# A change to a kernel

A Trainium2 kernel in Tile. Each change is traced through the code before it is run; then its result is given, and at the end why.

## The inputs

From the reference program:

~~~python
D_MODEL = 2048
BATCH = 1
SEQ = 256
DEPTH = 1
N_MIXERS = 4
GROUP_WIDTH = D_MODEL // N_MIXERS
N_HEADS_GLA = 4
N_HEADS_GDN = 4
N_POOL_GROUPS = 4
N_HEADS_FOX = 4
HEAD_DIM = GROUP_WIDTH // 4
GLA_KEY_DIM = HEAD_DIM // 2
GLA_GATE_RANK = 16
GLA_GATE_TAU = 16.0
GDN_CONV = 4
POOL_WINDOWS = (2, 4, 8, 16)
POOL_GROUP_DIM = GROUP_WIDTH // N_POOL_GROUPS
CHUNK = 64
FOX_BLOCK = 128
D_FF = 256 * int(math.ceil(8 * D_MODEL / 3 / 256))
FFN_CONV = 3
EPS = 1e-6
IN_SPLITS = (
    N_HEADS_GLA * GLA_KEY_DIM,
    N_HEADS_GLA * GLA_KEY_DIM,
    GROUP_WIDTH,
    GROUP_WIDTH,
    GLA_GATE_RANK,
    3 * GROUP_WIDTH,
    GROUP_WIDTH,
    N_HEADS_GDN,
    N_HEADS_GDN,
    GROUP_WIDTH,
    GROUP_WIDTH,
    GROUP_WIDTH,
    GROUP_WIDTH,
    N_HEADS_FOX,
)
IN_WIDTH = sum(IN_SPLITS)
SPLIT_IDX = tuple(sum(IN_SPLITS[:i + 1]) for i in range(len(IN_SPLITS) - 1))
HEAD_DIM_2 = 64
NSA_HEADS = 16
NSA_KV_HEADS = 2
NSA_HPG = NSA_HEADS // NSA_KV_HEADS
NEG = -1e30
def setup_inputs(seed=0):
    out = dict(first_inputs(seed))
    for name, value in second_inputs(seed + 1).items():
        if name != "x":
            out[name + "_2"] = value
    return out
def setup_inputs(seed=0):
    import zlib
    import numpy as np
    out = dict(_drawn_inputs(seed))
    spreads = {}
    factors = {'gla_w_lr': 3.4,
     'gla_b_lr': 8.0,
     'gla_norm': 4.491,
     'gdn_a_log': 6.163,
     'gdn_norm': 5.134,
     'pool_scale': 3.726,
     'fox_f_bias': 116.848,
     'ffn_conv_b': 8.0,
     'attn_norm_2': 7.218,
     'cmp_pos_k_2': 8.0,
     'sinks_2': 38.136,
     'ffn_norm_2': 41.7,
     'final_norm_2': 22.082,
     'cmp_pos_v_2': 8.0}
    for name, (base, spread) in spreads.items():
        noise = np.random.default_rng([zlib.crc32(name.encode()), seed]).standard_normal(out[name].shape)
        drawn = base * np.exp(spread * noise) if base else spread * noise
        out[name] = jnp.asarray(drawn.astype(out[name].dtype))
    for name, factor in factors.items():
        out[name] = (out[name] * factor).astype(out[name].dtype)
    return out
~~~

## The kernel

This version passes the check below. Parts that the changes do not touch are left out, as marked.

~~~python
import math
from contextlib import ExitStack
import numpy as np
import concourse.bass as bass
import concourse.tile as tile
from concourse import mybir
F32 = mybir.dt.float32
F32R = mybir.dt.float32r
I32 = mybir.dt.int32
U32 = mybir.dt.uint32
AF = mybir.ActivationFunctionType
ALU = mybir.AluOpType
AX = mybir.AxisListType
PSUM = bass.MemoryType.PSUM
DRAM = bass.MemoryType.DRAM
P = 128
T = 256
D = 2048
KT = D // P
DFF = 5632
FFT = DFF // P
FFG = DFF // 512
EPS = 1e-6
NEG = -1e30
NE = 16384
VEC = {}
# ... lines 27 to 33 left out
NVEC = _o
CST = {}
# ... lines 36 to 40 left out
NCST = _o
CSF = {}
# ... lines 43 to 47 left out
NCSF = _o
def lay(w, kq=4):
    k, n = w.shape
    return np.ascontiguousarray(
        w.reshape(k // (P * kq), kq, P, n // 512, 512).transpose(3, 0, 2, 1, 4)
    ).reshape(n // 512, k // (P * kq), P, kq * 512)
def lay_small(w):
    return np.ascontiguousarray(w.reshape(4, 4, P, 128).transpose(0, 2, 1, 3)).reshape(4, P, 512)
def cols(v):
    return np.ascontiguousarray(v).reshape(-1, P).T
def rep(v):
    return np.broadcast_to(np.ascontiguousarray(v).reshape(1, -1), (P, v.size))
def constants():
# ... lines 61 to 63 left out
    parts = {
        "ident": (s == t).astype(f), "ones": np.ones((P, P), f), "triu": (s <= t).astype(f),
        "iota": np.broadcast_to(a[None, :].astype(f), (P, P)),
        "cv0": (s >= 16 * np.arange(7)[None] + 31).astype(f),
        "cv1": (s + 128 >= 16 * np.arange(15)[None] + 31).astype(f),
    }
    cst = np.concatenate([parts[n] for n, _ in _cst_names], axis=1)
    sol = []
    for lv in range(7):
# ... lines 73 to 75 left out
    pinv = [np.broadcast_to((f(1.0) / np.minimum(pos, w).astype(f))[None], (P, 16)) for w in (2, 4, 8, 16)]
    parts = {
        "negM": np.where(s <= t, f(0), f(NEG)), "negS": np.where(t < s, f(0), f(NEG)),
        "negF": np.where(t <= s, f(0), f(NEG)), "sol": np.concatenate(sol, axis=1),
        "pinv": np.concatenate(pinv, axis=1),
    }
    csf = np.concatenate([parts[n] for n, _ in _csf_names], axis=1)
    gm = []
    for lv in range(7):
# ... lines 85 to 97 left out
    oh[32, 1, (dist < 0) | (dist >= 128)] = NEG
    return cst.astype(f), csf.astype(f), csi, oh.reshape(33, 768)
def prep(i):
    f = np.float32
    out = {}
    out["x"] = np.ascontiguousarray(i["x"][0].T.reshape(KT, P, T).transpose(1, 0, 2)).reshape(P, KT * T)
    wm = i["w_mod"][0]
    out["wmod"] = np.ascontiguousarray(wm.T).reshape(96, P, D)
# ... lines 106 to 108 left out
    seg = {n: w[:, o[j]:o[j + 1]] for j, n in enumerate(
        ["gq", "gk", "gv", "gg", "lr", "qkv", "dg", "db", "da", "pu", "fq", "fk", "fv", "ff"])}
    out["win"] = lay(np.concatenate(
        [seg["qkv"], seg["gq"], seg["gk"], seg["gv"], seg["fq"], seg["fk"], seg["fv"], seg["pu"], seg["dg"], seg["gg"]],
        axis=1))
# ... lines 114 to 120 left out
    out["poolw"] = np.ascontiguousarray(i["pool_w"][0].transpose(1, 0, 2)).reshape(P, 512)
    out["wout"] = lay(i["w_out"][0])
    out["wg"] = lay(i["ffn_w_gate"][0])
    out["wu"] = lay(i["ffn_w_up"][0])
# ... lines 125 to 131 left out
    def pairs(q):
        return q.reshape(D, 2, 8, 64).transpose(0, 2, 1, 3).reshape(D, 1024)
    out["win2"] = lay(np.concatenate([kc, vc, ks, kw, pairs(w2[:, :1024]), pairs(w2[:, 1840:2864])], axis=1))
    out["wkb"] = lay_small(kb)
# ... lines 136 to 158 left out
    out["cst"], out["csf"], out["csi"], out["oh"] = constants()
    return {n: np.ascontiguousarray(a) for n, a in out.items()}
class Model:
    def __init__(self, tc, A, out, dbg=None):
        self.tc, self.nc, self.A, self.out = tc, tc.nc, A, out
        self.dbg = dbg
        self.es = ExitStack()
        self.n = 0
        self.bg = []
        self.rate, self.credit = 1, 0
        self.todo_h, self.after = [], []
        self.forder = False
        self.share, self.cnt = 3, 0
        pool = self.pool
        self.cp = pool("const", 1)
        self.wp = pool("weights", 2)
        self.xp = pool("resid", 1)
        self.dp = pool("scratch", 1, space=DRAM)
        self.pp = self.pool("psum", 8, space=PSUM)
        self.consts()
    def pool(self, name, bufs, es=None, **kw):
        return (es or self.es).enter_context(self.tc.tile_pool(name=name, bufs=bufs, **kw))
    def t(self, pool, shape, dt=F32, tag=None, bufs=None):
        self.n += 1
        kw = {}
        if bufs is not None:
            kw["bufs"] = bufs
        return pool.tile(list(shape), dt, name=f"t{self.n}", tag=tag or f"t{self.n}", **kw)
    def show(self, name, ap):
        if self.dbg is not None:
            self.dbg(self, name, ap)
    def consts(self):
        nc = self.nc
        self.X = self.t(self.xp, [P, KT, T], tag="A")
        xv = self.A["x"].rearrange("p (k t) -> p k t", k=KT)
        self.vec = self.t(self.cp, [P, NVEC])
        nc.scalar.dma_start(self.vec, self.A["vec"])
# ... lines 196 to 212 left out
        nc.vector.tensor_scalar_mul(self.nsink, self.v("sinks"), -1.0)
        self.mod = self.t(self.cp, [P, 96])
        self.am = self.t(self.cp, [P, 32])
    def v(self, name, j=0, n=None):
        o, w = VEC[name]
        return self.vec[:, o + j:o + j + (w if n is None else n)]
    def c(self, name):
        o, w = CST[name]
        return self.cst[:, o:o + w]
    def raw(self, ap, n=2048):
        r = self.t(self.wp, [P, 2048], F32, tag="raw", bufs=3)
        self.nc.sync.dma_start(r[:, :n], ap)
        return r
    def unit(self, ap, n=2048, half=1024):
        nc = self.nc
        self.credit += self.rate
        while self.credit >= 1:
            self.credit -= 1
            if self.bg:
                self.bg.pop(0)()
        r = self.raw(ap, n)
        parts = []
        for o in range(0, n, half):
            w = min(half, n - o)
            h = self.t(self.wp, [P, 1024], F32R, tag="wh", bufs=3)
            l = self.t(self.wp, [P, 1024], F32R, tag="wl", bufs=3)
            nc.scalar.activation(h[:, :w], r[:, o:o + w], AF.Copy)
            self.cnt += 1
            eng = nc.gpsimd if self.share and self.cnt % self.share == 0 else nc.vector
            eng.tensor_sub(l[:, :w], r[:, o:o + w], h[:, :w].bitcast(F32))
            parts.append((h, l))
        return parts
    @staticmethod
    def at(parts, o, w, half=1024):
        h, l = parts[o // half]
        o %= half
        return h[:, o:o + w], l[:, o:o + w]
    def mm3(self, ps, wh, wl, xh, xl, start, stop):
        mm = self.nc.tensor.matmul
        mm(ps, wh, xh, start=start, stop=False, skip_group_check=True)
        mm(ps, wh, xl, start=False, stop=False, skip_group_check=True)
        mm(ps, wl, xh, start=False, stop=stop, skip_group_check=True)
    def bank(self, main=False):
        return self.t(self.pp, [P, 512], F32, tag="main" if main else "bank", bufs=3 if main else 5)
    def banks(self):
        return [self.bank(True), self.bank(True)]
    def all_banks(self):
        return [self.bank(j < 3) for j in range(8)]
    def fm_part(self, bk, hl, XH, XL, kts, first, last, major=False):
        todo = [(j, kt, f) for j, kt in enumerate(kts) for f in range(4)]
        if major or last and not first and self.forder:
            todo.sort(key=lambda x: x[2])
        for j, kt, f in todo:
            self.mm3(bk[f // 2][:, (f % 2) * T:(f % 2) * T + T], *self.at(hl, j * 512 + f * P, P),
                     XH[:, kt], XL[:, kt], first and j == 0 and f % 2 == 0, last and j == len(kts) - 1)
    def small_part(self, ps, hl, XH, XL, kts, first, last):
        for j, kt in enumerate(kts):
            self.mm3(ps, *self.at(hl, j * P, P), XH[:, kt], XL[:, kt], first and j == 0, last and j == len(kts) - 1)
    def tm_part(self, bk, hl, XH, XL, kts, first, last, major=False, n=512):
        todo = [(j, kt, tt) for j, kt in enumerate(kts) for tt in range(2)]
        if major:
            todo.sort(key=lambda x: x[2])
        for j, kt, tt in todo:
            h, l = self.at(hl, j * n, n, 2 * n)
            ts_ = slice(tt * P, tt * P + P)
            self.mm3(bk[tt][:, :n], XH[:, kt, ts_], XL[:, kt, ts_], h, l,
                     first and j == 0, last and j == len(kts) - 1)
    def fm_group(self, wap, XH, XL, nq=4):
        bk = self.banks()
        for q in range(nq):
            self.next_h()
            self.fm_part(bk, self.unit(wap[q]), XH, XL, range(4 * q, 4 * q + 4), q == 0, q == nq - 1)
        return bk
    def tm_group(self, wap, XH, XL, n=512):
        bk = self.banks()
        for q in range(4):
            self.tm_part(bk, self.unit(wap[q], 4 * n, 2 * n), XH, XL, range(4 * q, 4 * q + 4), q == 0, q == 3, n=n)
        return bk
    def rsqrt(self, out, ps, scale):
        nc = self.nc
        nc.scalar.activation(out, ps, AF.Ln, bias=self.eps, scale=scale)
        nc.scalar.activation(out, out, AF.Exp, scale=-0.5)
    def warm(self, src):
        w = self.t(self.hp, [P, 1], tag="warm", bufs=2)
        self.nc.scalar.activation(w, src, AF.Abs)
        self.nc.scalar.activation(w, w, AF.Ln, bias=1.0)
    def split(self, h, l, src):
        self.nc.scalar.activation(h, src, AF.Copy)
        self.nc.vector.tensor_sub(l, src, h.bitcast(F32))
    def colsum(self, acc, n, *more):
        ps = self.bank()
        for i, a in enumerate((acc,) + more):
            self.nc.tensor.matmul(ps[:, :n], self.ones, a, start=i == 0, stop=i == len(more))
        return ps[:, :n]
    def log1p(self, pool, e, shape, tag):
        nc = self.nc
        s = self.t(pool, shape, tag=tag + "s")
        z = self.t(pool, shape, tag=tag + "z")
        q = self.t(pool, shape, tag=tag + "q")
        nc.vector.tensor_scalar_add(q, e, 2.0)
        nc.vector.reciprocal(q, q)
# ... lines 314 to 316 left out
        for k in (13, 11, 9, 7, 5, 3):
            nc.vector.scalar_tensor_tensor(q, q, 1.0 / k, z, ALU.add, ALU.mult)
        nc.vector.scalar_tensor_tensor(q, q, 1.0, s, ALU.add, ALU.mult)
        nc.vector.tensor_scalar_mul(q, q, 2.0)
        return q
    def gemv(self, f):
        nc = self.nc
        two = self.t(self.gp, [P, 1], tag="gtwo")
        for q in range(2):
            s = slice(1024 * q, 1024 * q + 1024)
            r = self.t(self.gp, [P, 1024], F32, tag="graw")
            if self.after:
                nc.vector.tensor_copy(r[:, 0:1], self.after.pop())
            self.gq.dma_start(r, self.A["wmod"][f, :, s])
            init, dst = (self.v("bmod", f, 1), two) if q == 0 else (two, self.mod[:, f:f + 1])
            nc.vector.tensor_tensor_reduce(r, r, self.cb[:, s], 1.0, init, ALU.mult, ALU.add, dst)
    def make_h(self, k, rstd, mul, add=None):
        nc = self.nc
        h = self.t(self.hp, [P, T], tag="hraw", bufs=2)
        nc.vector.scalar_tensor_tensor(h, self.X[:, k], mul, rstd, ALU.mult, ALU.mult)
        if add is None:
            nc.scalar.activation(self.XH[:, k], h, AF.Copy)
            nc.vector.tensor_sub(self.XL[:, k], h, self.XH[:, k].bitcast(F32))
        else:
            nc.scalar.activation(self.XH[:, k], h, AF.Identity, bias=add)
            nc.vector.scalar_tensor_tensor(self.XL[:, k], h, add, self.XH[:, k].bitcast(F32), ALU.add, ALU.subtract)
    def plan_h(self, rstd, mul, add=None):
        self.forder = False
        self.todo_h = [lambda q=q: [self.make_h(k, rstd, mul(k), add(k) if add else None) for k in range(4 * q, 4 * q + 4)]
                       for q in range(4)]
    def next_h(self):
        if self.todo_h:
            self.todo_h.pop(0)()
    def new_h(self):
        self.XH = self.t(self.hp, [P, KT, T], F32R, tag="XH")
        self.XL = self.t(self.hp, [P, KT, T], F32R, tag="XL")
    def sumsq(self, acc, k, scale=1.0, keep=None):
        nc = self.nc
        if keep is not None:
            s = self.t(keep, [P, T], tag="sqk", bufs=8)
            nc.scalar.activation(s, self.X[:, k], AF.Square, scale=scale)
            return s
        if k == 0:
            nc.scalar.activation(acc, self.X[:, k], AF.Square, scale=scale)
        else:
            s = self.t(self.hp, [P, T], tag="hraw", bufs=2)
            nc.scalar.activation(s, self.X[:, k], AF.Square, scale=scale)
            nc.vector.tensor_add(acc, acc, s)
    def front(self):
        nc, A = self.nc, self.A
        es = ExitStack()
        self.hp = self.pool("hidden", 1)
        esM = ExitStack()
        ps = self.bank()[:, :T]
        for k in range(KT):
            sq = self.t(self.hp, [P, T], tag="hraw", bufs=2)
            nc.scalar.activation(sq, self.X[:, k], AF.Square)
            nc.tensor.matmul(ps, self.ones, sq, start=k == 0, stop=k == KT - 1)
        rstd = self.t(self.hp, [P, 2, T], tag="rstd")[:, 0]
        self.rsqrt(rstd, ps, 1.0 / D)
        self.new_h()
        part = self.pool("part", 1, es)
        GQ, GK = self.t(part, [P, 2, T]), self.t(part, [P, 2, T])
        GV, FV = self.t(part, [P, 2, 512]), self.t(part, [P, 2, 512])
        FQ, FK = self.X[:, 0:4], self.X[:, 4:8]
        esA1 = ExitStack()
        self.gp = self.pool("gemv0", 10, esA1)
        self.gq = nc.gpsimd
        bk = self.all_banks()
        b3, bk = bk[:2], bk[2:]
        XH, XL = self.XH, self.XL
        def half(g, lo, b, major=True):
            for q in (lo, lo + 1):
                f = self.tm_part if g in (4, 7) else self.fm_part
                f(b, self.unit(A["win"][g, q]), XH, XL, range(4 * q, 4 * q + 4), q == lo, q == lo + 1, major)
        dest = {3: (GQ, GK), 4: (GV[:, 0], GV[:, 1]), 5: (FQ[:, 0:2], FQ[:, 2:4]), 6: (FK[:, 0:2], FK[:, 2:4]),
                7: (FV[:, 0], FV[:, 1])}
        def keep(g, b):
            for i in range(2):
                nc.scalar.activation(dest[g][i], b[i], AF.Copy, scale=0.125 if (g, i) == (3, 0) else 1.0)
        def rest(g):
            b = self.banks()
            half(g, 2, b, False)
            for i in range(2):
                d = dest[g][i]
                ps = b[i] if len(d.shape) == 2 else b[i].rearrange("p (a t) -> p a t", a=2)
                if (g, i) == (3, 0):
                    nc.vector.scalar_tensor_tensor(d, ps, 0.125, d, ALU.mult, ALU.add)
                else:
                    nc.vector.tensor_add(d, ps, d)
        for j in range(4):
            kts = range(4 * j, 4 * j + 4)
            for k in kts:
                self.gemv(16 + k)
                self.gemv(k)
                nc.vector.scalar_tensor_tensor(self.am[:, k:k + 1], self.mod[:, 16 + k:17 + k], 1.0,
                                               self.v("nmix", k, 1), ALU.add, ALU.mult)
                self.make_h(k, rstd, self.am[:, k:k + 1], self.mod[:, k:k + 1])
            if j < 2:
                self.fm_part(b3, self.unit(A["win"][3, j]), XH, XL, kts, j == 0, j == 1, True)
            if j == 1:
                keep(3, b3)
            for g in range(3):
                self.fm_part(bk[2 * g:2 * g + 2], self.unit(A["win"][g, j]), XH, XL, kts, j == 0, j == 3)
            for g in (4, 5, 6, 7) if j == 1 else ():
                b = self.banks()
                half(g, 0, b)
                keep(g, b)
        self.Y = self.X
        esA1.close()
        self.gq = nc.sync
        self.gp = self.pool("gemv", 2, es)
        self.mp = self.pool("mix", 1, esM)
        self.csf = self.t(self.mp, [P, NCSF])
        nc.scalar.dma_start(self.csf, A["csf"])
        self.csi = self.t(self.mp, [P, 1024], I32)
        nc.scalar.dma_start(self.csi, A["csi"])
        wlr = self.t(self.mp, [16, 256])
        nc.scalar.dma_start(wlr, A["wlr"])
        poolw = self.t(self.mp, [P, 4, P])
        nc.scalar.dma_start(poolw, A["poolw"].rearrange("p (g d) -> p g d", g=4))
        sm = self.bank()[:, :T]
        for j in range(4):
            self.small_part(sm, self.unit(A["wsm"][j], 512), self.XH, self.XL, range(4 * j, 4 * j + 4), j == 0, j == 3)
        SM = self.t(self.mp, [P, T])
        nc.scalar.activation(SM, sm, AF.Copy)
        QK = self.t(self.mp, [P, 8, T], tag="gqk")
        V = self.t(self.mp, [P, 4, T], tag="gv4")
        for i in range(12):
            ps = bk[i // 2][:, (i % 2) * T:(i % 2) * T + T]
            w = [self.v("gconv", 12 * j + i, 1) for j in range(4)]
            y = QK[:, i] if i < 8 else V[:, i - 8]
            nc.scalar.activation(y, ps, AF.Copy, scale=w[3])
            for s in range(1, 4):
                nc.vector.scalar_tensor_tensor(y[:, s:], ps[:, :T - s], w[3 - s], y[:, s:], ALU.mult, ALU.add)
            nc.scalar.activation(y, y, AF.Silu)
        self.bg = [lambda f=f: self.gemv(f) for i in (2, 4, 3) for f in range(16 * i, 16 * i + 16)]
        self.rate = 2
        self.small(SM)
        self.gdn(QK, V)
        for g in (5, 6, 7):
            rest(g)
        self.fox(FQ, FK, FV)
        for g in (3, 4):
            rest(g)
        self.gla(SM, wlr, GQ, GK, GV)
        g = self.fm_group(A["win"][8], XH, XL)
        PU = self.t(self.mp, [P, 4, T], tag="gbv")
        for b in range(2):
            nc.scalar.activation(PU[:, 2 * b:2 * b + 2], g[b], AF.Copy)
        self.poolmix(PU, poolw)
        for gi, O in ((9, self.OD), (10, self.OG)):
            g = self.fm_group(A["win"][gi], XH, XL)
            for b in range(2):
                sg = self.t(self.mp, [P, 2, T], tag="g_U", bufs=2)
                nc.scalar.activation(sg, g[b], AF.Silu)
                nc.vector.tensor_mul(O[:, 2 * b:2 * b + 2], sg, O[:, 2 * b:2 * b + 2])
        self.show("Y", self.Y)
        esM.close()
        xb = self.pool("xold", 1, es)
        X = self.t(xb, [P, KT, T])
        nc.sync.dma_start(X, A["x"].rearrange("p (k t) -> p k t", k=KT))
        self.new_h()
        for q in (2, 3, 1, 0):
            s, y = slice(4 * q, 4 * q + 4), (8, 12, 4, 0)[q]
            self.split(self.XH[:, s], self.XL[:, s], self.Y[:, y:y + 4])
        self.X = self.t(self.xp, [P, KT, T], tag="A")
        kept = []
        acc = self.t(self.hp, [P, T], tag="acc")
        for qs in ((2, 3), (1, 0)):
            for fg in range(4):
                bk = self.banks()
                self.forder = fg == 3 and qs[0] != 2
                for n, q in enumerate(qs):
                    self.fm_part(bk, self.unit(A["wout"][fg, q]), self.XH, self.XL, range(4 * q, 4 * q + 4), n == 0, n == 1)
                for f in range(4):
                    k = 4 * fg + f
                    dst, src = (X, X) if qs[0] == 2 else (self.X, X)
                    nc.vector.scalar_tensor_tensor(dst[:, k], bk[f // 2][:, (f % 2) * T:(f % 2) * T + T],
                                                   self.mod[:, 32 + k:33 + k], src[:, k], ALU.mult, ALU.add)
                    if qs[0] != 2:
                        kept.append(self.sumsq(acc, k, keep=xb if fg == 3 else None))
                if qs[0] != 2 and fg == 1:
                    self.warm(self.X[:, 7, 0:1])
        while self.bg:
            self.bg.pop(0)()
        nc.vector.scalar_tensor_tensor(self.am[:, 16:32], self.mod[:, 64:80], 1.0, self.v("nffn"), ALU.add, ALU.mult)
        ps = self.colsum(acc, T, *kept[12:])
        rstd = self.t(self.hp, [P, 2, T], tag="rstd")[:, 0]
        self.rsqrt(rstd, ps, 1.0 / D)
        self.new_h()
        self.plan_h(rstd, lambda k: self.am[:, 16 + k:17 + k], lambda k: self.mod[:, 48 + k:49 + k])
        self.show("X2", self.X)
        es.close()
    def small(self, SM):
        nc, mp = self.nc, self.mp
        ps = self.bank()
        for tt in range(2):
            nc.tensor.transpose(ps[:, tt * P:tt * P + P], SM[:, tt * P:tt * P + P], self.ident)
        S = self.t(mp, [P, 4, P], tag="g_L", bufs=2)[:, 0:2]
        nc.scalar.activation(S, ps[:, :256], AF.Copy)
        self.beta = self.t(mp, [P, 2, 4])
        nc.scalar.activation(self.beta, S[:, :, 32:36], AF.Exp, scale=-1.0)
        nc.vector.tensor_scalar_add(self.beta, self.beta, 1.0)
        nc.vector.reciprocal(self.beta, self.beta)
        z = self.t(mp, [P, 2, 2, 4])
        for k, n in ((0, "dtb"), (1, "fbias")):
            nc.vector.tensor_tensor(z[:, :, k], S[:, :, 64 + 32 * k:68 + 32 * k],
                                    self.v(n)[:, None, :].to_broadcast([P, 2, 4]), ALU.add)
        e = self.t(mp, [P, 2, 2, 4])
        nc.scalar.activation(e, z, AF.Abs)
        nc.scalar.activation(e, e, AF.Exp, scale=-1.0)
        l = self.log1p(mp, e, [P, 2, 2, 4], "sl")
        na = self.t(mp, [P, 4])
        nc.scalar.activation(na, self.v("alog"), AF.Exp)
        nc.vector.tensor_scalar_mul(na, na, -1.0)
        self.g = self.t(mp, [P, 2, 4])
        nc.vector.scalar_tensor_tensor(self.g, z[:, :, 0], 0.0, l[:, :, 0], ALU.max, ALU.add)
        nc.vector.tensor_tensor(self.g, self.g, na[:, None, :].to_broadcast([P, 2, 4]), ALU.mult)
        self.f = self.t(mp, [P, 2, 4])
        nc.vector.scalar_tensor_tensor(self.f, z[:, :, 1], 0.0, l[:, :, 1], ALU.min, ALU.subtract)
    def rows(self, col, n):
        ps = self.bank()
        for h in range(n):
            self.nc.tensor.transpose(ps[:, h * P:h * P + P], col[:, h:h + 1].to_broadcast([P, P]), self.ident)
        return ps
    def headnorm(self, ps, dst, wcol, tt):
        nc, mp = self.nc, self.mp
        sq = self.t(mp, [P, 512], tag="g_P", bufs=2)
        nc.scalar.activation(sq, ps, AF.Square)
        s = self.colsum(sq, 512)
        r = self.t(mp, [P, 512], tag="g_T", bufs=2)
        self.rsqrt(r, s, 1.0 / P)
        v = lambda a: a.rearrange("p (h t) -> p h t", h=4)
        nc.vector.scalar_tensor_tensor(dst[:, :, tt * P:tt * P + P], v(ps), wcol, v(r), ALU.mult, ALU.mult)
    def gdn(self, Y, V):
        nc, mp = self.nc, self.mp
# ... lines 554 to 559 left out
        for i in range(4):
# ... lines 561 to 566 left out
            nc.vector.scalar_tensor_tensor(Y[:, 2 * i:2 * i + 2], Y[:, 2 * i:2 * i + 2], P ** -0.5 if i < 2 else 1.0, rv,
                                           ALU.mult, ALU.mult)
        Q, K = Y[:, 0:4], Y[:, 4:8]
        ps = new()
# ... lines 571 to 575 left out
        nb = self.t(mp, [P, 4])
        nc.vector.scalar_tensor_tensor(nb, eg, -1.0, self.beta[:, 1], ALU.mult, ALU.mult)
        BV = self.t(mp, [P, 2, 4, P], tag="gbv")
        for c in range(2):
            cs = slice(c * P, c * P + P)
            ps = new()
            for h in range(4):
# ... lines 583 to 585 left out
        AT = self.t(mp, [P, 2, 4, P], tag="gv4")
        QE = self.t(mp, [P, 4, P], tag="g_qe")
        kd = self.t(mp, [P, 4])
        gl = self.t(mp, [P, 4])
        U = []
        for c in range(2):
            cs = slice(c * P, c * P + P)
            gr = self.rows(gc[:, c], 4)
            grv = v4(gr)
# ... lines 595 to 614 left out
            L = self.t(mp, [P, 4, P], tag="g_L", bufs=2)
# ... lines 616 to 621 left out
        ps = new()
# ... lines 623 to 625 left out
        ps = new()
        for h in range(4):
            ti.transpose(ps[:, h * P:h * P + P], K[:, h, 0:P], self.ident)
        KD = self.t(mp, [P, 4, P], tag="g_dt")
        for h in range(4):
            nc.scalar.activation(KD[:, h], ps[:, h * P:h * P + P], AF.Copy, scale=kd[:, h:h + 1])
        ps = new()
        for h in range(4):
            ti.matmul(ps[:, h * P:h * P + P], KD[:, h], u0[:, h], start=True, stop=True)
        S = self.t(mp, [P, 4, P], tag="g_ds")
        nc.scalar.activation(S, ps, AF.Copy)
        ps = new()
# ... lines 638 to 642 left out
        ps = new()
# ... lines 644 to 648 left out
        ps = new()
# ... lines 650 to 652 left out
        ps = new()
# ... lines 654 to 657 left out
    def inverse(self, L):
# ... lines 659 to 663 left out
        U = self.t(mp, [P, 4, P], tag="g_U", bufs=2)
        Ti = self.t(mp, [P, 4, P], tag="g_T", bufs=2)
        M = self.t(mp, [P, 4, P], tag="g_M", bufs=2)
        nc.vector.tensor_mul(M, L, sol(0))
        ps = new()
# ... lines 669 to 672 left out
        for lv in range(1, 7):
            M = self.t(mp, [P, 4, P], tag="g_M", bufs=2)
# ... lines 675 to 690 left out
    def gla(self, SM, wlr, Q, K, V):
# ... lines 692 to 694 left out
        ps = new()
        for tt in range(2):
# ... lines 697 to 706 left out
        ps = new()
# ... lines 708 to 714 left out
        ATT = self.t(mp, [P, 2, 4, P], tag="l_att")
        nc.vector.memset(ATT, 0.0)
        CR = self.t(mp, [P, 2, 2, P], tag="g_er")
        def scores(ke, qe, st):
            ps = [new(), new()]
            for n, (p, s0, t0) in enumerate(st):
                for a in range(2):
                    r = slice(64 * a, 64 * a + 64)
                    ti.matmul(ps[a][:, n * P:n * P + P], ke[r, p * T + s0 * P:p * T + s0 * P + P],
                              qe[r, p * T + t0 * P:p * T + t0 * P + P], start=True, stop=True)
            return ps
        for lv in range(9):
            if lv == 7:
                ke, qe = Kf, Qf
            else:
                B = 2 << lv
                E = self.t(mp, [P, 512], tag="g_M", bufs=2)
# ... lines 732 to 756 left out
        for tt in range(2):
            ps = new()
            for h in range(4):
                o, hs = ps[:, h * P:h * P + P], slice(h * P, h * P + P)
                ti.matmul(o, V[:, tt, hs], ATT[:, h % 2, 2 * (h // 2) + tt], start=True, stop=tt == 0)
                if tt:
                    ti.matmul(o, V[:, 0, hs], CR[:, h % 2, h // 2], start=False, stop=True)
            self.headnorm(ps, self.OG, self.v("glan"), tt)
        self.show("OG", self.OG)
    def fox(self, Q, K, V):
        nc, mp, ti = self.nc, self.mp, self.nc.tensor
        new = lambda: self.bank()
        ps = new()
        ti.matmul(ps[:, 0:4], self.c("triu"), self.f[:, 0], start=True, stop=True)
        ti.matmul(ps[:, 4:8], self.c("triu"), self.f[:, 1], start=True, stop=False)
        ti.matmul(ps[:, 4:8], self.ones, self.f[:, 0], start=False, stop=True)
        F = self.t(mp, [P, 8])
        nF = self.t(mp, [P, 8])
        nc.vector.tensor_copy(F, ps[:, 0:8])
        nc.vector.tensor_scalar_mul(nF, ps[:, 0:8], -1.0)
        FR = self.t(mp, [P, 4, 2, P], tag="l_att")
# ... lines 778 to 781 left out
        for h in range(4):
            PT = self.t(mp, [P, 4, P], tag="g_L", bufs=2)
            pst = new()
            for tt in range(2):
# ... lines 786 to 788 left out
                B = self.t(mp, [P, 512], tag="g_T", bufs=2)
                Ft = F[:, 4 * tt + h:4 * tt + h + 1]
                if tt:
                    nc.vector.tensor_scalar_add(B[:, :P], FR[:, h, 0], Ft)
                nc.vector.scalar_tensor_tensor(B[:, tt * P:n], FR[:, h, tt], Ft, negF, ALU.add, ALU.add)
                nc.vector.scalar_tensor_tensor(B[:, :n], ps[:, :n], P ** -0.5, B[:, :n], ALU.mult, ALU.add)
                m = self.t(mp, [P, 1], tag="f_m", bufs=4)
                nc.vector.tensor_reduce(m, B[:, :n], AX.X, ALU.max, negate=True)
# ... lines 797 to 804 left out
            ps = new()
            hs = slice(h * P, h * P + P)
            ti.matmul(ps[:, 0:P], V[:, 0, hs], PT[:, 0], start=True, stop=True)
            ti.matmul(ps[:, P:T], V[:, 0, hs], PT[:, 1], start=True, stop=False)
            ti.matmul(ps[:, P:T], V[:, 1, hs], PT[:, 2], start=False, stop=True)
            nc.scalar.activation(self.Y[:, h], ps[:, :T], AF.Copy)
    def poolmix(self, Uu, poolw):
        nc, mp, ti = self.nc, self.mp, self.nc.tensor
        for g in range(4):
# ... lines 814 to 821 left out
            d = self.t(mp, [P, 512], tag="g_M", bufs=2)[:, :T]
            nc.vector.tensor_mul(d[:, :16], a[:, :16], self.csf[:, o:o + 16])
            nc.vector.tensor_sub(d[:, :16], d[:, :16], Uu[:, g, :16])
            nc.vector.scalar_tensor_tensor(d[:, 16:], a[:, 16:], 0.5 ** (g + 1), Uu[:, g, 16:], ALU.mult, ALU.subtract)
            ps = self.bank()
            ti.matmul(ps[:, :T], poolw[:, g], d, start=True, stop=True)
            nc.scalar.activation(self.Y[:, 4 + g], ps[:, :T], AF.Copy, scale=self.v("pscale", g, 1))
    def ffn(self):
        nc, A = self.nc, self.A
        es = ExitStack()
        fp = self.pool("ffn", 2, es)
        self.gp = self.pool("gemv", 3, es)
        self.share = 0
        blocks = [(0, 3), (3, 6), (6, 9), (9, 11)]
        acc = self.t(self.hp, [P, T], tag="acc")
        acc2 = self.t(fp, [P, T], tag="acc2", bufs=1)
        pend = None
        kept = []
        def down(b, AH, AL, last):
            g0, g1 = blocks[b]
            for fg in range(4):
                bk = self.banks()
                self.forder = fg == 3 and last
                for q in range(g0, g1):
                    self.fm_part(bk, self.unit(A["wd"][fg, q]), AH, AL, range(4 * (q - g0), 4 * (q - g0) + 4),
                                 q == g0, q == g1 - 1)
                for f in range(4):
                    k = 4 * fg + f
                    nc.vector.scalar_tensor_tensor(self.X[:, k], bk[f // 2][:, (f % 2) * T:(f % 2) * T + T],
                                                   self.mod[:, 80 + k:81 + k], self.X[:, k], ALU.mult, ALU.add)
                    if last:
                        kp = fp if fg == 3 else None
                        kept.append((self.sumsq(acc, k, keep=kp), self.sumsq(acc2, k, scale=self.v("nfin", k, 1), keep=kp)))
                if last and fg == 1:
                    self.warm(self.X[:, 7, 0:1])
        for b, (g0, g1) in enumerate(blocks):
            AH = self.t(fp, [P, 12, T], F32R, tag="AH")
            AL = self.t(fp, [P, 12, T], F32R, tag="AL")
            for g in range(g0, g1):
                pg = self.fm_group(A["wg"][g], self.XH, self.XL)
                gs = self.t(fp, [P, 4, T], tag="gs")
                for f in range(4):
# ... lines 864 to 867 left out
                    for s in (1, 2):
                        nc.vector.scalar_tensor_tensor(gs[:, f, s:], ps[:, :T - s], w[2 - s], gs[:, f, s:], ALU.mult, ALU.add)
                    nc.scalar.activation(gs[:, f], gs[:, f], AF.Silu)
                pu = self.fm_group(A["wu"][g], self.XH, self.XL)
                for h in range(2):
                    a = gs[:, 2 * h:2 * h + 2]
                    nc.vector.tensor_mul(a, a, pu[h].rearrange("p (a t) -> p a t", a=2))
                    o = 4 * (g - g0) + 2 * h
                    self.split(AH[:, o:o + 2], AL[:, o:o + 2], a)
                if g == 0:
                    self.after = [AL[:, 0, 0:1].bitcast(F32)] * 3
                    self.bg = [lambda f=f: self.gemv(f) for f in range(80, 96)]
                    self.rate = 0.35
            if b == 1:
                self.relative(fp, AL[0:1, 11, 0:1].bitcast(F32))
            if pend:
                down(*pend, False)
            pend = (b, AH, AL)
        down(*pend, True)
        kept = kept[12:]
        ps = self.colsum(acc, T, *(a for a, _ in kept))
        ps2 = self.bank()[:, :T]
        for i, a in enumerate([acc2] + [b for _, b in kept]):
            nc.tensor.matmul(ps2, self.ones, a, start=i == 0, stop=False)
        for i, a in enumerate([acc] + [a for a, _ in kept]):
            nc.tensor.matmul(ps2, self.epsm, a, start=False, stop=i == 4)
        r = self.t(self.hp, [P, 2, T], tag="rstd")
        nc.scalar.activation(r[:, 0], ps2, AF.Ln, bias=self.eps2, scale=1.0 / D)
        nc.scalar.activation(r[:, 1], ps, AF.Ln, bias=self.eps, scale=1.0 / D)
        nc.scalar.activation(r, r, AF.Exp, scale=-0.5)
        self.new_h()
        self.plan_h(r[:, 0], lambda k: self.wan[:, k:k + 1])
        self.r3 = r[:, 1]
        es.close()
    def relative(self, pool, after):
        nc = self.nc
        rel = self.t(pool, [33, 32], bufs=1)
        nc.vector.tensor_copy(rel[0:1, 0:1], after)
        nc.gpsimd.dma_start(rel, self.A["rel"])
        oh = self.t(pool, [33, 2, 384], bufs=1)
        nc.gpsimd.dma_start(oh, self.A["oh"].rearrange("b (a x) -> b a x", a=2))
        relD = self.t(self.dp, [32, 384])
        self.relR = self.t(self.dp, [32, P, 384])
        for a in range(2):
            ps = self.bank()
            nc.tensor.matmul(ps[0:16, :384], rel[:, 16 * a:16 * a + 16], oh[:, a], start=True, stop=True)
            row = self.t(pool, [16, 384], tag="relrow", bufs=1)
            nc.scalar.activation(row, ps[0:16, :384], AF.Copy)
            h = slice(16 * a, 16 * a + 16)
            nc.gpsimd.dma_start(relD[h], row)
            nc.gpsimd.dma_start(self.relR[h], relD[h][:, None, :].to_broadcast([16, P, 384]))
    def bias_pair(self, a, i):
        b = self.t(self.ap, [P, 2, T], tag="bias", bufs=3)
        rv = self.relR[:, :, :]
        src = bass.AP(tensor=rv.tensor, offset=rv.offset + (16 * a + i) * P * 384 + 127,
                      ap=[[383, P], [8 * P * 384, 2], [1, T]])
        self.nc.gpsimd.dma_start(b, src)
        return b
    def attention(self):
        nc, A, ti = self.nc, self.A, self.nc.tensor
        es = ExitStack()
        ap = self.pool("att", 1, es)
        self.ap = ap
        new = self.bank
        XH, XL = self.XH, self.XL
        w2c = self.t(ap, [P, 192])
        nc.gpsimd.dma_start(w2c, A["w2c"])
        bk = self.banks()
        kbp = self.bank(True)
# ... lines 937 to 943 left out
        KCV = self.t(ap, [P, 2, T])
        nc.scalar.activation(KCV, bk[0], AF.Copy)
        KS = self.t(ap, [P, 3, T])
# ... lines 947 to 949 left out
        def q_group(gi):
            qb = self.fm_group(A["win2"][1 + gi], XH, XL)
            Q = self.t(ap, [P, 4, T], tag="q", bufs=2)
            for b in range(2):
                nc.scalar.activation(Q[:, 2 * b:2 * b + 2], qb[b], AF.Copy, scale=0.125)
            return Q
        g = self.tm_group(A["wtm"], XH, XL, 432)
        VV = self.t(ap, [P, 2, 384])
        GT = self.t(ap, [P, 2, 48])
        for tt in range(2):
# ... lines 960 to 963 left out
        SW = self.t(ap, [P, 2, T])
        nc.gpsimd.dma_start(SW[0:64], KCV[64:128])
        nc.gpsimd.dma_start(SW[64:128], KCV[0:64])
        KCC = self.t(ap, [P, 16])
        VCC = self.t(ap, [16, 2, 64])
        Q0 = q_group(0)
        for a in range(2):
            KP = self.t(ap, [P, 16, 30], tag="kp", bufs=2)
# ... lines 972 to 996 left out
        def heads(gi, Q):
            for j in range(4):
                i = 4 * (gi % 2) + j
                bias = self.bias_pair(gi // 2, i)
                O = self.t(ap, [P, 2, P], tag="otm", bufs=2)
# ... lines 1002 to 1010 left out
        kept = []
        def project(qs, last):
            for q in qs:
                s = slice(4 * q, 4 * q + 4)
# ... lines 1015 to 1038 left out
        ps = self.colsum(acc, T, *kept[12:])
        rstd = self.t(self.hp, [P, 2, T], tag="rstd")[:, 0]
# ... lines 1041 to 1045 left out
    def logits(self, out, m, ps, bias, init=3e38):
        self.nc.vector.tensor_tensor_reduce(out, ps, bias, -1.0, init, ALU.add, ALU.min, m)
    def nsa_pair(self, q, KS, KCC, VV, VCC, gates, bias, O):
        nc, ap, ti, new = self.nc, self.ap, self.nc.tensor, self.bank
        rows = [slice(0, 64), slice(64, 128)]
        ps = [[new(), new()] for _ in range(2)]
        for tt in range(2):
# ... lines 1053 to 1063 left out
        B = []
# ... lines 1065 to 1118 left out
    def swa_pair(self, q, KS, VV, bias, O, i):
        nc, ap, ti, new = self.nc, self.ap, self.nc.tensor, self.bank
        rows = [slice(0, 64), slice(64, 128)]
        ps = [new(), new()]
# ... lines 1123 to 1129 left out
        B = []
# ... lines 1131 to 1158 left out
    def peer(self):
        nc, A, ti = self.nc, self.A, self.nc.tensor
# ... lines 1161 to 1165 left out
        XH, XL = self.XH, self.XL
        sub = self.t(sp, [P, 2, P])
        nc.gpsimd.dma_start(sub, A["subk"].rearrange("p (a n) -> p a n", a=2))
        GE = self.t(self.dp, [32, P, 4 * T])
        GD = self.t(self.dp, [8, P, P, 32])
        E1 = self.t(sp, [P, 2, 8, 16])
        E2 = self.t(sp, [P, 2, 8, 16])
        GG = self.t(sp, [P, 2, 8, 16])
        def scores(g):
            qb = self.fm_group(A["wq"][g], XH, XL)
            Q = self.t(sp, [P, 4, T], tag="q", bufs=1)
            for b in range(2):
                nc.scalar.activation(Q[:, 2 * b:2 * b + 2], qb[b], AF.Copy)
            for tt in range(2):
# ... lines 1180 to 1182 left out
                S = self.t(sp, [P, 4, P], tag="s", bufs=4)
# ... lines 1184 to 1186 left out
        ET = self.t(sp, [P, 3, T])
        GH = self.t(sp, [P, 2, T], F32R)
        def turn():
            for j, src in enumerate((E1, E2, GG)):
                ps = new()
                for tt in range(2):
                    ti.transpose(ps[:, tt * P:tt * P + P], src[:, tt].rearrange("p h k -> p (h k)"), self.ident)
                nc.scalar.activation(ET[:, j], ps[:, :T], AF.Copy)
            self.split(GH[:, 0], GH[:, 1], ET[:, 2])
        iota = self.c("iota")
        GB = [None]
        XT = self.t(ep, [P, 2, D])
        def residual(tt, c):
            ps = new()
            for j in range(4):
                ti.transpose(ps[:, j * P:j * P + P], self.X[:, 4 * c + j, tt * P:tt * P + P], self.ident)
            nc.scalar.activation(XT[:, tt, 512 * c:512 * c + 512], ps, AF.Copy)
# ... lines 1204 to 1222 left out
        self.rate = 0.34
# ... lines 1224 to 1243 left out
        bk = self.all_banks()
        def rows(hl, WH, WL, e, first, last, tts=(0, 1), cs=range(4)):
            for tt in tts:
                t = slice(tt * P, tt * P + P)
                for c in cs:
                    self.mm3(bk[4 * tt + c], WH[:, e, t], WL[:, e, t], *self.at(hl, c * 512, 512), first, last)
        for g in range(32):
# ... lines 1251 to 1254 left out
            WH = self.t(vp, [P, 4, T], F32R, tag="gwh")
            WL = self.t(vp, [P, 4, T], F32R, tag="gwl")
# ... lines 1257 to 1279 left out
        for tt in range(2):
# ... lines 1281 to 1303 left out
    def select(self, S, E1, E2, GG, g, tt, a):
        nc, sp = self.nc, self.sp
        V = self.t(sp, [P, 2, 16], tag="sv", bufs=2)
        I = self.t(sp, [P, 2, 16], U32, tag="si", bufs=2)
        If = self.t(sp, [P, 2, 16], tag="sif", bufs=2)
# ... lines 1309 to 1312 left out
        C = self.t(sp, [P, 16, 16], tag="sc", bufs=2)
# ... lines 1314 to 1320 left out
        G = GG[:, tt, h]
# ... lines 1322 to 1328 left out
        M = self.t(sp, [P, 2, 16, 16], tag="sm", bufs=1)
# ... lines 1330 to 1336 left out
    def top16(self, s, v, i):
        nc = self.nc
        nc.vector.max(v[:, 0:8], s)
        nc.vector.max_index(i[:, 0:8], v[:, 0:8], s)
        nc.vector.match_replace(s, v[:, 0:8], s, -3e38)
        nc.vector.max(v[:, 8:16], s)
        nc.vector.max_index(i[:, 8:16], v[:, 8:16], s)
    def close(self):
        self.es.close()
def model_kernel(tc, A, out):
    m = Model(tc, A, out)
    m.front()
    m.ffn()
    m.attention()
    m.peer()
    m.close()
def kernel(**inputs):
# ... lines 1354 to 1356 left out
    arrays, A = {}, {}
    for name, a in prep({n: np.asarray(v) for n, v in inputs.items()}).items():
        arrays[f"in_{name}"] = a
        A[name] = nc.dram_tensor(f"in_{name}", a.shape, mybir.dt.from_np(a.dtype), kind="ExternalInput").ap()
    out = nc.dram_tensor("out_0", (T, D), F32, kind="ExternalOutput").ap()
# ... lines 1362 to 1366 left out
~~~

## The check

Each version is built for the chip and then run in the instruction-level simulator with its race detector on. The run must end, and the outputs must be finite and agree with the reference within bounds. A version can fail by a data race, a semaphore race, a deadlock, NaN or inf, wrong values, a read of memory that it has not written, or a refusal by the build. The simulator fills memory that was never written with NaN and refuses most reads of bytes that still belong to an earlier tile. Tile gives a tile its slot at its first write; tiles of one tag take their slots in the order in which the code first writes them, while other ready work may be reordered; a deadlock over slots is found when the kernel is built.

## Change 1, to the kernel above

~~~diff
--- before.py
+++ after.py
@@ -168,7 +168,6 @@
         self.rate, self.credit = 1, 0
         self.todo_h, self.after = [], []
         self.forder = False
-        self.share, self.cnt = 3, 0
         pool = self.pool
         self.cp = pool("const", 1)
         self.wp = pool("weights", 2)
@@ -223,7 +222,7 @@
         r = self.t(self.wp, [P, 2048], F32, tag="raw", bufs=3)
         self.nc.sync.dma_start(r[:, :n], ap)
         return r
-    def unit(self, ap, n=2048, half=1024):
+    def unit(self, ap, n=2048, half=1024, whole=False):
         nc = self.nc
         self.credit += self.rate
         while self.credit >= 1:
@@ -231,27 +230,36 @@
             if self.bg:
                 self.bg.pop(0)()
         r = self.raw(ap, n)
+        if whole:
+            return r
         parts = []
         for o in range(0, n, half):
             w = min(half, n - o)
             h = self.t(self.wp, [P, 1024], F32R, tag="wh", bufs=3)
             l = self.t(self.wp, [P, 1024], F32R, tag="wl", bufs=3)
             nc.scalar.activation(h[:, :w], r[:, o:o + w], AF.Copy)
-            self.cnt += 1
-            eng = nc.gpsimd if self.share and self.cnt % self.share == 0 else nc.vector
-            eng.tensor_sub(l[:, :w], r[:, o:o + w], h[:, :w].bitcast(F32))
+            nc.vector.tensor_sub(l[:, :w], r[:, o:o + w], h[:, :w].bitcast(F32))
             parts.append((h, l))
         return parts
     @staticmethod
     def at(parts, o, w, half=1024):
+        if not isinstance(parts, list):
+            return parts[:, o:o + w], None
         h, l = parts[o // half]
         o %= half
         return h[:, o:o + w], l[:, o:o + w]
     def mm3(self, ps, wh, wl, xh, xl, start, stop):
         mm = self.nc.tensor.matmul
+        if wl is None or xl is None:
+            mm(ps, wh, xh, start=start, stop=stop, skip_group_check=True)
+            return
         mm(ps, wh, xh, start=start, stop=False, skip_group_check=True)
         mm(ps, wh, xl, start=False, stop=False, skip_group_check=True)
         mm(ps, wl, xh, start=False, stop=stop, skip_group_check=True)
+    def act(self, hl, XH, XL, kt, ts=slice(None)):
+        if isinstance(hl, list):
+            return XH[:, kt, ts], XL[:, kt, ts]
+        return self.XF[kt][:, ts], None
     def bank(self, main=False):
         return self.t(self.pp, [P, 512], F32, tag="main" if main else "bank", bufs=3 if main else 5)
     def banks(self):
@@ -264,10 +272,10 @@
             todo.sort(key=lambda x: x[2])
         for j, kt, f in todo:
             self.mm3(bk[f // 2][:, (f % 2) * T:(f % 2) * T + T], *self.at(hl, j * 512 + f * P, P),
-                     XH[:, kt], XL[:, kt], first and j == 0 and f % 2 == 0, last and j == len(kts) - 1)
+                     *self.act(hl, XH, XL, kt), first and j == 0 and f % 2 == 0, last and j == len(kts) - 1)
     def small_part(self, ps, hl, XH, XL, kts, first, last):
         for j, kt in enumerate(kts):
-            self.mm3(ps, *self.at(hl, j * P, P), XH[:, kt], XL[:, kt], first and j == 0, last and j == len(kts) - 1)
+            self.mm3(ps, *self.at(hl, j * P, P), *self.act(hl, XH, XL, kt), first and j == 0, last and j == len(kts) - 1)
     def tm_part(self, bk, hl, XH, XL, kts, first, last, major=False, n=512):
         todo = [(j, kt, tt) for j, kt in enumerate(kts) for tt in range(2)]
         if major:
@@ -275,7 +283,7 @@
         for j, kt, tt in todo:
             h, l = self.at(hl, j * n, n, 2 * n)
             ts_ = slice(tt * P, tt * P + P)
-            self.mm3(bk[tt][:, :n], XH[:, kt, ts_], XL[:, kt, ts_], h, l,
+            self.mm3(bk[tt][:, :n], *self.act(hl, XH, XL, kt, ts_), h, l,
                      first and j == 0, last and j == len(kts) - 1)
     def fm_group(self, wap, XH, XL, nq=4):
         bk = self.banks()
@@ -340,6 +348,13 @@
         else:
             nc.scalar.activation(self.XH[:, k], h, AF.Identity, bias=add)
             nc.vector.scalar_tensor_tensor(self.XL[:, k], h, add, self.XH[:, k].bitcast(F32), ALU.add, ALU.subtract)
+    def make_whole(self, k, rstd, mul, add):
+        nc = self.nc
+        x = self.XF[k]
+        nc.vector.scalar_tensor_tensor(x, self.X[:, k], mul, rstd, ALU.mult, ALU.mult)
+        nc.vector.tensor_scalar_add(x, x, add)
+        nc.scalar.activation(self.XH[:, k], x, AF.Copy)
+        nc.vector.tensor_sub(self.XL[:, k], x, self.XH[:, k].bitcast(F32))
     def plan_h(self, rstd, mul, add=None):
         self.forder = False
         self.todo_h = [lambda q=q: [self.make_h(k, rstd, mul(k), add(k) if add else None) for k in range(4 * q, 4 * q + 4)]
@@ -376,6 +391,9 @@
         self.rsqrt(rstd, ps, 1.0 / D)
         self.new_h()
         part = self.pool("part", 1, es)
+        esF = ExitStack()
+        XF = self.t(self.pool("whole", 1, esF), [P, KT, T])
+        self.XF = [XF[:, k] for k in range(KT)]
         GQ, GK = self.t(part, [P, 2, T]), self.t(part, [P, 2, T])
         GV, FV = self.t(part, [P, 2, 512]), self.t(part, [P, 2, 512])
         FQ, FK = self.X[:, 0:4], self.X[:, 4:8]
@@ -388,7 +406,7 @@
         def half(g, lo, b, major=True):
             for q in (lo, lo + 1):
                 f = self.tm_part if g in (4, 7) else self.fm_part
-                f(b, self.unit(A["win"][g, q]), XH, XL, range(4 * q, 4 * q + 4), q == lo, q == lo + 1, major)
+                f(b, self.unit(A["win"][g, q], whole=lo == 0), XH, XL, range(4 * q, 4 * q + 4), q == lo, q == lo + 1, major)
         dest = {3: (GQ, GK), 4: (GV[:, 0], GV[:, 1]), 5: (FQ[:, 0:2], FQ[:, 2:4]), 6: (FK[:, 0:2], FK[:, 2:4]),
                 7: (FV[:, 0], FV[:, 1])}
         def keep(g, b):
@@ -411,19 +429,20 @@
                 self.gemv(k)
                 nc.vector.scalar_tensor_tensor(self.am[:, k:k + 1], self.mod[:, 16 + k:17 + k], 1.0,
                                                self.v("nmix", k, 1), ALU.add, ALU.mult)
-                self.make_h(k, rstd, self.am[:, k:k + 1], self.mod[:, k:k + 1])
+                self.make_whole(k, rstd, self.am[:, k:k + 1], self.mod[:, k:k + 1])
             if j < 2:
-                self.fm_part(b3, self.unit(A["win"][3, j]), XH, XL, kts, j == 0, j == 1, True)
+                self.fm_part(b3, self.unit(A["win"][3, j], whole=True), XH, XL, kts, j == 0, j == 1, True)
             if j == 1:
                 keep(3, b3)
             for g in range(3):
-                self.fm_part(bk[2 * g:2 * g + 2], self.unit(A["win"][g, j]), XH, XL, kts, j == 0, j == 3)
+                self.fm_part(bk[2 * g:2 * g + 2], self.unit(A["win"][g, j], whole=True), XH, XL, kts, j == 0, j == 3)
             for g in (4, 5, 6, 7) if j == 1 else ():
                 b = self.banks()
                 half(g, 0, b)
                 keep(g, b)
         self.Y = self.X
         esA1.close()
+        esF.close()
         self.gq = nc.sync
         self.gp = self.pool("gemv", 2, es)
         self.mp = self.pool("mix", 1, esM)
@@ -451,7 +470,7 @@
                 nc.vector.scalar_tensor_tensor(y[:, s:], ps[:, :T - s], w[3 - s], y[:, s:], ALU.mult, ALU.add)
             nc.scalar.activation(y, y, AF.Silu)
         self.bg = [lambda f=f: self.gemv(f) for i in (2, 4, 3) for f in range(16 * i, 16 * i + 16)]
-        self.rate = 2
+        self.rate = 1.25
         self.small(SM)
         self.gdn(QK, V)
         for g in (5, 6, 7):
@@ -476,10 +495,7 @@
         xb = self.pool("xold", 1, es)
         X = self.t(xb, [P, KT, T])
         nc.sync.dma_start(X, A["x"].rearrange("p (k t) -> p k t", k=KT))
-        self.new_h()
-        for q in (2, 3, 1, 0):
-            s, y = slice(4 * q, 4 * q + 4), (8, 12, 4, 0)[q]
-            self.split(self.XH[:, s], self.XL[:, s], self.Y[:, y:y + 4])
+        self.XF = [self.Y[:, y + k] for y in (8, 12, 4, 0) for k in range(4)]
         self.X = self.t(self.xp, [P, KT, T], tag="A")
         kept = []
         acc = self.t(self.hp, [P, T], tag="acc")
@@ -488,7 +504,7 @@
                 bk = self.banks()
                 self.forder = fg == 3 and qs[0] != 2
                 for n, q in enumerate(qs):
-                    self.fm_part(bk, self.unit(A["wout"][fg, q]), self.XH, self.XL, range(4 * q, 4 * q + 4), n == 0, n == 1)
+                    self.fm_part(bk, self.unit(A["wout"][fg, q], whole=True), None, None, range(4 * q, 4 * q + 4), n == 0, n == 1)
                 for f in range(4):
                     k = 4 * fg + f
                     dst, src = (X, X) if qs[0] == 2 else (self.X, X)
@@ -831,7 +847,6 @@
         es = ExitStack()
         fp = self.pool("ffn", 2, es)
         self.gp = self.pool("gemv", 3, es)
-        self.share = 0
         blocks = [(0, 3), (3, 6), (6, 9), (9, 11)]
         acc = self.t(self.hp, [P, T], tag="acc")
         acc2 = self.t(fp, [P, T], tag="acc2", bufs=1)
~~~

### Trace

1. The diff in order.
- `__init__`: drops `share, cnt`.
- `unit`: gains `whole`, which returns the fp32 `raw` tile (3 slots of 8 KiB). The low-half subtract always goes to VectorE.
- `at`, `mm3`, `act`: a non-list operand gives one matmul with `self.XF[kt]`.
- `fm_part`, `small_part`, `tm_part`: take activations through `act`.
- `make_whole`: writes `XF[k]`, then `XH[:, k]` and `XL[:, k]`.
- `front`, start: pool "whole" with `XF` `[P, 16, 256]`, 16 KiB per partition.
- `half` and the `j` loop: use `whole`; `esF.close()` follows `esA1.close()`.
- `self.rate`: 2 becomes 1.25.
- Output projection: `new_h` and the four `split` calls are removed; `XF` becomes 16 views of `self.Y`; `unit(A["wout"]...)` is whole.
- `ffn`: drops `self.share = 0`.

2. Removal of `share` and `cnt`. The printed readers were in `unit` and `ffn`, and both are gone. The replacement `nc.vector.tensor_sub` reads SBUF `r` and `h` and writes SBUF `l`, all legal for VectorE. Closed.

3. Does a whole weight take the right slice? For `fm_part`, `j=0,f=0` reads columns 0:128, `j=1,f=2` reads 768:896, and `j=3,f=3` reads 1920:2048. The raw tile has 2048 columns filled by `dma_start(r[:, :n], ap)`. In `tm_part`, `j=3` reads 1536:2048 and `mm3` receives the activation as stationary, `[128,128]`, and the weight as moving, `[128,512]`. `wh` and `xh` are both F32. All 2048 columns have a writer.

4. Do the accumulation flags survive with one matmul instead of three? For `b3`, `j=0` passes `first` true, and `f=0` starts bank 0 while `f=2` starts bank 1. With `major=True` the order is all j of f=0, then f=1 with start false. The Trainium skill's PSUM page says a first-flag matmul clears bits over the bank, and later unflagged ones overwrite where the bit is clear. Columns 256:512 are therefore overwritten first and accumulated afterwards. At `j=1` `first` is false. The last matmul takes `stop=stop`. This holds.

5. Does `make_whole` write each byte before its read? At `j=0` it fills k=0..3, and `fm_part` reads kts 0..3. At `j=1`, `half(g, 0, b)` reads kts 0..7, all written. At `j=3`, k=12..15 precede the reads of 12..15. The value is X·mul·rstd+add, the same as before. `XH` and `XL` are still filled for `rest` and the later groups. `keep(5, ...)` writes `self.X[:, 0:4]` at j=1 after k=0..7 were consumed, and `keep(6, ...)` writes 4:8, also consumed. The operands are SBUF ones on VectorE and ScalarE.

6. Pool order and space: `part` opens, then `whole`, then `gemv0`; `esA1` closes before `esF`, which is last-in, first-out. Known terms: weights 48 KiB, resid 16, XH and XL 32, part 12, whole 16, gemv0 about 40, small hidden tiles about 5, giving 169 KiB. `consts` is partly left out, so the total cannot be formed; the printed part does not reach 208 KiB.

7. Does the slower rate leave `mod[:, 32+k]` unwritten? The background list begins with f=32..47. Five `rest` calls make 10 units and three `fm_group` calls make 12, so 22 units at 1.25 pop 27 before the projection. The 16 needed columns are in program order ahead of it. The other 21 are popped in the projection or by `while self.bg`, before `am[:, 16:32]` is computed. Closed.

8. Output projection, which tile does it read? `self.Y = self.X` is the tile made with `self.t(self.xp, [P, KT, T], tag="A")`, and `self.xp = pool("resid", 1)` gives tag "A" one slot. `XF[0..3]` = Y[8..11], `XF[4..7]` = Y[12..15], `XF[8..11]` = Y[4..7], `XF[12..15]` = Y[0..3]. The mapping matches the removed splits.

9. When does that slot change owner? `self.X = self.t(self.xp, ..., tag="A")` makes the second tile, which takes its slot at its first write. In the first pass, qs=(2,3), `dst` is the `xold` tile `X`, so nothing writes `self.X`. In the second, qs=(1,0), `fg=0`, `f=0`, the `scalar_tensor_tensor` writes `self.X[:, 0]`. Formerly the last readers of Y were the `split` calls, which all precede this. Now who reads Y last?

10. Second pass by hand. `fg=0`: matmuls of q=1 and q=0 read Y[12..15] and Y[8..11], then the first write of `self.X`. `fg=1`: matmuls read the same Y blocks again. `fg=3`: they read them a last time. A tile's release depends on all of its accessors, so Y's slot is freed only after the `fg=3` matmuls. The `fg=0` write must wait for them.

11. Could the `fg=3` matmuls simply run ahead of that write? `banks()` takes two tiles of tag "main", with `bufs=3`. `fg=0` holds two slots. `fg=1` can take the third for its first bank and needs one of the `fg=0` banks for its second. Those are released only after `scalar_tensor_tensor` has read them, and the first two of these reads are `f=0` and `f=1`, writing `self.X[:, 0]` and `self.X[:, 1]`. The first holds for Y's release. No bank for `fg=1`'s second half becomes free, so `fg=3` is never reached.

12. The cycle is: first write of `self.X` → slot "A" → release of Y → `fg=3` matmuls → a "main" bank → that same `scalar_tensor_tensor`. Reordering cannot help, since `fg=1..3` need six further bank tiles and at most one slot is spare. The `raw` tiles do not relieve it either.

13. Remaining places: `new_h` after `rsqrt` still gives fresh XH and XL for `plan_h`. Passing `None, None` is safe because `act` uses `XF` for a non-list. The fully fp32 product loses no accuracy through rounding of its own.

14. Weighing: the slot cycle on tag "A" is independent of schedule and stands in printed lines; no other fault was found. The forecast is that the build finds a deadlock over slots in the second pass of the output projection.

Verdict before the run: it deadlocks (chance of passing: 3 in 100).

### Result

The version deadlocked.

~~~text
DeadlockException: Deadlock detected!
Tile t660_3368 (needed by I-3667, InstTensorScalarPtr from kernel.py::511) is waiting for a slot of tag 'A' of pool 'resid' (bufs=1); all of that tag's slots are held by t1_69.
Tile t725_3682 (needed by I-3694, InstMatmult from kernel.py::254) is waiting for a slot of tag 'main' of pool 'psum' (bufs=3); all of that tag's slots are held by t708_3608, t709_3609, t724_3681.
Tile t751_3793 (needed by I-3794, InstDMACopy from kernel.py::223) is waiting for a slot of tag 'raw' of pool 'weights' (bufs=3); all of that tag's slots are held by t729_3690, t733_3715, t744_3761.
If the tiles on a line above must be live at the same time, raise bufs= for their tag or give some of them another tag.
  line 1377, in kernel: with tile.TileContext(nc) as tc:
~~~

## Trying a fix

Steps 9 to 12 found it: t1_69 is `self.Y`, t660_3368 the new `self.X`, and t725_3682 the second `fg=1` bank behind t708_3608, t709_3609 and t724_3681. Only Y[8..15] is read in the second pass, so those blocks need a copy outside tag "A".

~~~diff
--- before.py
+++ after.py
@@ -496,5 +496,8 @@
         X = self.t(xb, [P, KT, T])
         nc.sync.dma_start(X, A["x"].rearrange("p (k t) -> p k t", k=KT))
-        self.XF = [self.Y[:, y + k] for y in (8, 12, 4, 0) for k in range(4)]
+        YC = self.t(self.hp, [P, 8, T], tag="XH")
+        for o in (4, 0):
+            nc.vector.tensor_copy(YC[:, o:o + 4], self.Y[:, 8 + o:12 + o])
+        self.XF = [YC[:, k] for k in range(8)] + [self.Y[:, y + k] for y in (4, 0) for k in range(4)]
         self.X = self.t(self.xp, [P, KT, T], tag="A")
         kept = []
~~~

The last readers of `self.Y` become the first pass and two copies, all ahead of the first write of `self.X`. `YC` takes 8 of the 16 KiB of the "XH" slot, whose old readers are done, and `new_h` follows its last matmul, so no space is added. The fp32 copies keep the values. What remains is a fault hidden behind the deadlock, such as a race in left-out lines, which seems unlikely. Chance of passing: 88 in 100.

The patched version passed the check.

The run confirms that the cycle is gone, that space suffices and that the values hold; the patched version was not run on a chip. The patch cures the fault for the check. It gives up a part of the change: Y[8..15] is copied again, while Y[0..7] is still read directly. A tag of its own for the new `self.X` would also break the cycle, at 16 KiB more in "resid", which no run tested.

## Why change 1 failed

A tile holds its slot until every accessor is done, and a new tile of the tag takes the slot at its first write. The rule comes from Tile. Here the first write of the new `self.X` waits for Y's readers up to `fg=3`, and those wait for a "main" bank that only that write's own group can free; the build reported this cycle. Before the change, the `self.split(...)` calls protected these lines: they were Y's last readers and stood ahead of every write of the new `self.X`.

On a chip. The build stops while the instructions are being ordered, so no program exists and nothing reaches a chip.

The trace in hindsight. The forecast was right, by the real cause. Steps 9 to 12 decided it, and they hold. Step 2 counts `ffn` among the readers of `share`; its line `self.share = 0` only writes it, and the printed reader was in `unit` alone, so the step's conclusion stands. Recounted: 22 units at 1.25 give 27 pops with 21 left, the known space terms sum to 169 KiB, and three later groups need six banks. The deadlocked run does not test steps 4, 5 and 7, but the patched version keeps those lines unchanged and passes. Step 6 left its total open because `consts` is partly left out; the patched version leaves the pools of that moment unchanged and fits, and its copy of 8 KiB lies within the existing "XH" slot. No other fault was named, and none showed once the deadlock was gone.

To carry over. When a change removes a copy and lets later matmuls read the old tile directly, find that tile's new last reader and check whether a new tile that needs its slot is first written before it in the code. Then check whether the remaining readers can run without that write, and count the slots they need, here the PSUM banks.
